# Sample-token layout in the window stores and sample attention, full-height low-part score matmuls, and rebalanced engine work in the attention phase

A Trainium2 kernel in Tile, reviewed for correctness before it was run.

## The reference

~~~python
import math
import jax, jax.numpy as jnp
from jax import lax
import numpy as np
D_MODEL = 1024
BATCH = 1
SEQ = 512
DEPTH = 1
DEC_BATCH = 8
DEC_SEQ = 8
PAST_LEN = 1024
PAGE_SIZE = 128
H_RET = 8
DK_RET = 64
DV_RET = 64
D_RET = H_RET * DV_RET
RET_CHUNK = 128
H_ATT = 8
HD_ATT = 64
D_ATT = H_ATT * HD_ATT
BRANCHES = ((128, 1), (512, 4), (2048, 16))
MAX_WINDOW = 2048
Q_BLOCK = 128
D_MIX = D_RET + D_ATT
D_IN = 2 * H_RET * DK_RET + 2 * D_RET + 3 * D_ATT
D_FF = 2816
CONV_W = 3
EPS = 1e-6
kernel_name = 'hybrid_retention_dilated_attn_convffn_step'
def _rmsnorm(x, w):
    xf = x.astype(jnp.float32)
    y = xf * lax.rsqrt(jnp.mean(xf * xf, axis=-1, keepdims=True) + EPS)
    return (y * w.astype(jnp.float32)).astype(x.dtype)
def _retention(q, k, v, s0):
    B, T = q.shape[0], q.shape[1]
    C = math.gcd(T, RET_CHUNK)
    nc = T // C
    lg = jnp.log1p(-jnp.exp2(-5.0 - jnp.arange(H_RET, dtype=jnp.float32)))
    i = jnp.arange(C, dtype=jnp.float32)
    diff = i[:, None] - i[None, :]
    intra = jnp.where(diff >= 0, jnp.exp(lg[:, None, None] * jnp.maximum(diff, 0.0)), 0.0)
    q_dec = jnp.exp(lg[None, :] * (i[:, None] + 1.0))[None, :, :, None]
    k_dec = jnp.exp(lg[None, :] * (C - 1.0 - i[:, None]))[None, :, :, None]
    c_dec = jnp.exp(lg * C)[None, :, None, None]
    def to_chunks(a):
        return a.astype(jnp.float32).reshape(B, nc, C, H_RET, a.shape[-1]).swapaxes(0, 1)
    qc = to_chunks(q)
    kc = to_chunks(k) * (DK_RET ** -0.5)
    vc = to_chunks(v)
    def step(S, inp):
        qi, ki, vi = inp
        sc = jnp.einsum('bihd,bjhd->bhij', qi, ki) * intra
        o = jnp.einsum('bhij,bjhe->bihe', sc, vi) + jnp.einsum('bihd,bhde->bihe', qi, S) * q_dec
        S = S * c_dec + jnp.einsum('bjhd,bjhe->bhde', ki * k_dec, vi)
        return S, o
    S, o = lax.scan(step, s0.astype(jnp.float32), (qc, kc, vc))
    o = o.swapaxes(0, 1).reshape(B, T, H_RET, DV_RET)
    return o, S
def _dilated_attention(q, q_pos, k_all, v_all, k_start):
    slopes = jnp.exp2(-8.0 * jnp.arange(1, H_ATT + 1, dtype=jnp.float32) / H_ATT)
    qf = q.astype(jnp.float32) * (HD_ATT ** -0.5)
    ms, dens, nums = [], [], []
    for window, dil in BRANCHES:
        dist = dil * jnp.arange(window // dil + 1, dtype=jnp.int32)
        local = q_pos[:, None] - dist[None, :] - k_start
        valid = local >= 0
        idx = jnp.maximum(local, 0)
        kg = k_all[:, idx].astype(jnp.float32)
        vg = v_all[:, idx].astype(jnp.float32)
        s = jnp.einsum('bqhd,bqnhd->bhqn', qf, kg) - slopes[:, None, None] * dist.astype(jnp.float32)
        s = jnp.where(valid, s, -jnp.inf)
        m = jnp.max(s, axis=-1)
        p = jnp.exp(s - m[..., None])
        ms.append(m)
        dens.append(jnp.sum(p, axis=-1))
        nums.append(jnp.einsum('bhqn,bqnhd->bqhd', p, vg))
    M = ms[0]
    for m in ms[1:]:
        M = jnp.maximum(M, m)
    num = 0.0
    den = 0.0
    for m, dn, nm in zip(ms, dens, nums):
        sc = jnp.exp(m - M)
        num = num + nm * sc.transpose(0, 2, 1)[..., None]
        den = den + dn * sc
    return num / den.transpose(0, 2, 1)[..., None]
def _layer(x, ret_s0, win_k, win_v, conv_s0, pos0, norm1_w, w_in, ret_gn_w, ret_gn_b, w_out,
           norm2_w, w_up, conv_w, conv_b, w_down):
    B, T = x.shape[0], x.shape[1]
    h = _rmsnorm(x, norm1_w)
    proj = h @ w_in
    sizes = (H_RET * DK_RET, H_RET * DK_RET, D_RET, D_RET, D_ATT, D_ATT, D_ATT)
    points = [sum(sizes[:j]) for j in range(1, len(sizes))]
    rq, rk, rv, rg, aq, ak, av = jnp.split(proj, points, axis=-1)
    ro, ret_s = _retention(rq.reshape(B, T, H_RET, DK_RET), rk.reshape(B, T, H_RET, DK_RET),
                           rv.reshape(B, T, H_RET, DV_RET), ret_s0)
    mu = jnp.mean(ro, axis=-1, keepdims=True)
    var = jnp.mean(jnp.square(ro - mu), axis=-1, keepdims=True)
    ro = ((ro - mu) * lax.rsqrt(var + EPS)).reshape(B, T, D_RET)
    ro = ro * ret_gn_w.astype(jnp.float32) + ret_gn_b.astype(jnp.float32)
    ro = jax.nn.silu(rg.astype(jnp.float32)) * ro
    ak = ak.reshape(B, T, H_ATT, HD_ATT)
    av = av.reshape(B, T, H_ATT, HD_ATT)
    k_all = jnp.concatenate([win_k.astype(ak.dtype), ak], axis=1)
    v_all = jnp.concatenate([win_v.astype(av.dtype), av], axis=1)
    k_start = pos0 - win_k.shape[1]
    qb = math.gcd(T, Q_BLOCK)
    nb = T // qb
    q_blocks = aq.reshape(B, nb, qb, H_ATT, HD_ATT).swapaxes(0, 1)
    pos_blocks = (pos0 + jnp.arange(T, dtype=jnp.int32)).reshape(nb, qb)
    ao = lax.map(lambda blk: _dilated_attention(blk[0], blk[1], k_all, v_all, k_start),
                 (q_blocks, pos_blocks))
    ao = ao.swapaxes(0, 1).reshape(B, T, D_ATT)
    keep = min(MAX_WINDOW, k_all.shape[1])
    x = x + jnp.concatenate([ro, ao], axis=-1).astype(x.dtype) @ w_out
    h = _rmsnorm(x, norm2_w)
    ua, ub = jnp.split(h @ w_up, [D_FF], axis=-1)
    buf = jnp.concatenate([conv_s0.astype(ua.dtype), ua], axis=1)
    conv = conv_b
    for j in range(CONV_W):
        conv = conv + buf[:, j:j + T] * conv_w[j]
    x = x + (jax.nn.silu(conv) * ub) @ w_down
    return (x, ret_s.astype(ret_s0.dtype), k_all[:, -keep:], v_all[:, -keep:], buf[:, -(CONV_W - 1):])
def setup_inputs(seed: int = 0) -> dict:
    key = jax.random.key(seed)
    ks = jax.random.split(key, 20)
    win_rows = min(MAX_WINDOW, PAST_LEN)
    nrm = jax.random.normal
    f32 = jnp.float32
    return {
        'x_prompt': nrm(ks[0], (BATCH, SEQ, D_MODEL), f32),
        'x_sample': nrm(ks[1], (DEC_BATCH, DEC_SEQ, D_MODEL), f32),
        'state_ret': 0.5 * nrm(ks[2], (DEC_BATCH, H_RET, DK_RET, DV_RET), f32),
        'cache_win_k': nrm(ks[3], (DEC_BATCH, win_rows, H_ATT, HD_ATT), f32),
        'cache_win_v': nrm(ks[4], (DEC_BATCH, win_rows, H_ATT, HD_ATT), f32),
        'state_conv': nrm(ks[5], (DEC_BATCH, CONV_W - 1, D_FF), f32),
        'norm1_w': 1.0 + 0.02 * nrm(ks[6], (D_MODEL,), f32),
        'w_in': nrm(ks[7], (D_MODEL, D_IN), f32) * D_MODEL ** -0.5,
        'ret_gn_w': 1.0 + 0.02 * nrm(ks[8], (D_RET,), f32),
        'ret_gn_b': 0.02 * nrm(ks[9], (D_RET,), f32),
        'w_out': nrm(ks[10], (D_MIX, D_MODEL), f32) * D_MIX ** -0.5,
        'norm2_w': 1.0 + 0.02 * nrm(ks[11], (D_MODEL,), f32),
        'w_up': nrm(ks[12], (D_MODEL, 2 * D_FF), f32) * D_MODEL ** -0.5,
        'conv_w': nrm(ks[13], (CONV_W, D_FF), f32) * CONV_W ** -0.5,
        'conv_b': 0.02 * nrm(ks[14], (D_FF,), f32),
        'w_down': nrm(ks[15], (D_FF, D_MODEL), f32) * D_FF ** -0.5,
        'normf_w': 1.0 + 0.02 * nrm(ks[16], (D_MODEL,), f32),
    }
def reference(x_prompt, x_sample, state_ret, cache_win_k, cache_win_v, state_conv, norm1_w, w_in,
              ret_gn_w, ret_gn_b, w_out, norm2_w, w_up, conv_w, conv_b, w_down, normf_w):
    weights = (norm1_w, w_in, ret_gn_w, ret_gn_b, w_out, norm2_w, w_up, conv_w, conv_b, w_down)
    b = x_prompt.shape[0]
    zero_ret = jnp.zeros((b, H_RET, DK_RET, DV_RET), x_prompt.dtype)
    empty_kv = jnp.zeros((b, 0, H_ATT, HD_ATT), x_prompt.dtype)
    zero_conv = jnp.zeros((b, CONV_W - 1, D_FF), x_prompt.dtype)
    hp, hs = x_prompt, x_sample
    for _ in range(DEPTH):
        hp, ret_p, wk_p, wv_p, conv_p = _layer(hp, zero_ret, empty_kv, empty_kv, zero_conv, 0, *weights)
        hs, ret_s, wk_s, wv_s, conv_s = _layer(hs, state_ret, cache_win_k, cache_win_v, state_conv,
                                               PAST_LEN, *weights)
    y_prompt = _rmsnorm(hp, normf_w)
    y_sample = _rmsnorm(hs, normf_w)
    return (y_prompt, y_sample, ret_p, ret_s, wk_p, wv_p, wk_s, wv_s, conv_p, conv_s)
_drawn_inputs = setup_inputs
def setup_inputs(seed=0):
    import zlib
    import numpy as np
    out = dict(_drawn_inputs(seed))
    spreads = {}
    factors = {'ret_gn_w': 6.819, 'ret_gn_b': 6.786, 'norm2_w': 2.755, 'conv_b': 5.992, 'normf_w': 2.864}
    for name, (base, spread) in spreads.items():
        noise = np.random.default_rng([zlib.crc32(name.encode()), seed]).standard_normal(out[name].shape)
        drawn = base * np.exp(spread * noise) if base else spread * noise
        out[name] = __import__('jax').numpy.asarray(drawn.astype(out[name].dtype))
    for name, factor in factors.items():
        out[name] = (out[name] * factor).astype(out[name].dtype)
    return out
~~~

## The kernel before

This version passed the check below.

Parts that the change does not touch are left out, as marked.

~~~python
import math
from contextlib import ExitStack
import numpy as np
import concourse.bass as bass
import concourse.tile as tile
from concourse import mybir
from concourse._compat import with_exitstack
F32 = mybir.dt.float32
F32R = mybir.dt.float32r
I32 = mybir.dt.int32
AF = mybir.ActivationFunctionType
OP = mybir.AluOpType
AX = mybir.AxisListType
PSUM = bass.MemoryType.PSUM
P = 128
D = 1024
NP = 512
NS = 64
T = NP + NS
H2 = T // 2
B = 8
TS = 8
PAST = 1024
H = 8
DH = 64
DFF = 2816
NF = DFF // P
KD = D // P
KEYS = 768
SK = KEYS + TS
EPS = 1e-6
C0 = 224
def _constants():
# ... lines 34 to 36 left out
    pos = np.concatenate([np.arange(NP), np.tile(np.arange(TS), B)])
# ... lines 38 to 123 left out
def decoder_step(ctx, tc, a):
# ... lines 125 to 127 left out
    cst = ctx.enter_context(tc.tile_pool(name="cst", bufs=1))
    wp = ctx.enter_context(tc.tile_pool(name="wp", bufs=3))
    big = ctx.enter_context(tc.tile_pool(name="big", bufs=2))
    psd = ctx.enter_context(tc.tile_pool(name="psd", bufs=2, space=PSUM))
    psm = []
    def mtile():
        return psm[0].tile([P, 512], F32, name="m", tag="m")
# ... lines 135 to 141 left out
    def dtile():
        return psd.tile([P, 1024], F32, name="d", tag="d")
# ... lines 144 to 148 left out
    IN_ORDER = [4 * sec + hp for hp in range(4) for sec in (1, 2, 0)]
# ... lines 150 to 155 left out
    NFH = 11
# ... lines 157 to 170 left out
    def w_load_part(i, c0, c1):
        _, w, m, k0, k1 = chunks[i]
        if i not in raw:
            raw[i] = wp.tile([P, 8, P], F32, name="wraw", tag="wraw", bufs=3)
        c1 = min(c1, k1 - k0)
        sp.dma_start(raw[i][:, c0:c1], wsrc(w, m, k0 + c0, k0 + c1))
    def w_split_hi(i, c0=0, c1=None):
        if i >= len(chunks) or i in split and c0 == 0:
            return
        if i not in split:
            split[i] = [wp.tile([P, 8, P], F32R, name="whi", tag="whi", bufs=2), None]
        c = slice(c0, c1 or chunks[i][4] - chunks[i][3])
        act.activation(split[i][0][:, c], raw[i][:, c], AF.Copy)
    def w_split_lo(i, c0=0, c1=None):
        if i >= len(chunks) or split[i][1] is not None and c0 == 0:
            return
        if split[i][1] is None:
            split[i][1] = wp.tile([P, 8, P], F32R, name="wlo", tag="wlo", bufs=2)
# ... lines 189 to 198 left out
    def w_next(key):
# ... lines 200 to 203 left out
        return i, split.pop(i)
    def dense(ps, key, xhi, xlo, k0, k1, first, last, rows=None, made=None):
        i, (hi, lo) = w_next(key)
        w_split_hi(i + 1)
# ... lines 208 to 222 left out
    ident = cst.tile([P, P], F32, name="ident")
    small = cst.tile([P, 128 + 64 + 8 + 16 + 40 + 40 + 8 + 128], F32, name="small")
# ... lines 225 to 238 left out
    vec = cst.tile([P, 112], F32, name="vec")
# ... lines 240 to 242 left out
    xT = cst.tile([P, KD, T], F32, name="xT")
    rstd_b = cst.tile([P, T], F32, name="rstd_b")
    stat = cst.tile([P, 40], F32, name="stat")
    def rows_of(j):
        return (P, slice(j * P, (j + 1) * P)) if j < 4 else (NS, slice(NP, T))
    def rsqrt_steps(dst, v, t):
        dve.tensor_scalar(dst.bitcast(I32), v.bitcast(I32), -0.5, 1597463007.0, op0=OP.mult, op1=OP.add)
        for _ in range(3):
# ... lines 251 to 253 left out
            dve.scalar_tensor_tensor(dst, t, 1.5, dst, op0=OP.add, op1=OP.mult)
    def rsqrt(dst, v, t):
        for _ in rsqrt_steps(dst, v, t):
            pass
    def rstd_cols(dst, ss, n):
        dve.tensor_scalar(ss, ss, 1.0 / n, EPS, op0=OP.mult, op1=OP.add)
        rsqrt(dst, ss, stat[:, 35:40])
    def row_broadcast(dst, cols):
        p1, p2 = mtile(), mtile()
        for j in range(5):
# ... lines 264 to 271 left out
    xhi = big.tile([P, KD, T], F32R, name="bhi", tag="bhi", bufs=1)
    xlo = big.tile([P, KD, T], F32R, name="blo", tag="blo", bufs=1)
    xhis, xlos = [xhi[:, k] for k in range(KD)], [xlo[:, k] for k in range(KD)]
    ldx = ctx.enter_context(ExitStack())
    ld = ldx.enter_context(tc.tile_pool(name="ld", bufs=1, reuse_waits="tile"))
    psxx = ctx.enter_context(ExitStack())
    psx = psxx.enter_context(tc.tile_pool(name="psx", bufs=2, space=PSUM, reuse_waits="tile"))
    xn = ld.tile([P, 5, D], F32, name="xn")
    vrows = ld.tile([P, P], F32, name="vrows")
# ... lines 281 to 300 left out
    junk = ld.tile([P, 512], F32, name="junk")
    junk2 = ld.tile([P, 512], F32, name="junk2")
    def squares(j, h, eng):
        r, _ = rows_of(j)
        x = xn[:r, j, h * 512:(h + 1) * 512]
# ... lines 306 to 311 left out
    def load_kdec(hp):
        kds[hp] = cst.tile([P, T], F32, name="kdec", tag="kdec", bufs=1)
# ... lines 314 to 320 left out
    def xt_tile():
        return psx.tile([P, 1024], F32, name="px", tag="px")
# ... lines 323 to 334 left out
    def x_tiles():
# ... lines 336 to 338 left out
        for k in range(KD):
# ... lines 340 to 346 left out
            yield 560.0, 200.0 if k % 2 == 0 else 1000.0
        while len(free) < KD:
            yield None
        dve.tensor_add(ss, ss, ss_b)
        dve.tensor_scalar(ss, ss, 1.0 / D, EPS, op0=OP.mult, op1=OP.add)
        yield from rsqrt_steps(rstd, ss, stat[:, 35:40])
        yield 0.0, 2000.0
        ps = xt_tile()
        for j in range(5):
            r, s = rows_of(j)
            pe.transpose(ps[:, s], rstd[:r, j:j + 1].to_broadcast([r, P]), ident[:r, :r])
        pe.transpose(ps[:, 640:752], vrows[:112], ident[:112, :112])
        act.copy(rstd_b, ps[:, :T])
        scaled.append(1)
        dve.tensor_copy(vec[:, KD:], ps[:, 640 + KD:752])
        yield 550.0, 1500.0
# ... lines 363 to 370 left out
    def in_first():
# ... lines 372 to 375 left out
        for _, _, i, k in steps:
            while k not in split_k or (i, k // 4) not in wk:
                yield None
            hi, lo = split[i]
            for wt, x in ((hi, xhis), (hi, xlos), (lo, xhis)):
                for s in range(2):
                    pe.matmul(ps[i][:, C0 + s * H2:C0 + (s + 1) * H2], wt[:, k], x[k][:, s * H2:(s + 1) * H2],
                              start=k == 0 and wt is hi and x is xhis, stop=k == KD - 1 and wt is lo)
            if k == KD - 1:
                state["use"] += 1
                split.pop(i)
                if i == 0:
                    w_split_hi(2)
                    w_split_lo(2)
            if i == 1 and k > 4:
                w_load(k - 1)
            yield 738.0, 0.0
        m = IN_ORDER[2]
        while len(free) < KD:
            yield None
        first[m] = xt_tile()
        yield from dense(first[m], ("in", m, 0), xhis, xlos, 0, KD, True, True)
    mg.add(x_tiles())
    mg.add(w_first(), None, 300.0)
# ... lines 400 to 404 left out
    mp = mid.enter_context(tc.tile_pool(name="mid", bufs=1, reuse_waits="tile"))
    roT = mp.tile([P, 4, T], F32, name="roT")
    aoT = mp.tile([P, 4, T], F32, name="aoT")
    atp = mid.enter_context(tc.tile_pool(name="atp", bufs=2, reuse_waits="tile"))
    qbs = []
    for i in range(2):
        t = atp.tile([P, B, 32], F32, name=f"qb{i}", bufs=1)
        pool.memset(t, 0.0)
        qbs.append(t)
    rpx = mid.enter_context(ExitStack())
    rp = rpx.enter_context(tc.tile_pool(name="ret", bufs=2, reuse_waits="tile"))
    def natural(src, dst):
        yield from room(2)
        p1, p2 = mtile(), mtile()
        for j in range(5):
            r, s = rows_of(j)
            pe.transpose((p1[:, s] if j < 4 else p2[:NS, :P]), src[:, s], ident)
        yield 550.0, 300.0
        act.copy(dst[:, 0:4], p1.rearrange("p (j c) -> p j c", j=4))
        dve.tensor_copy(dst[:NS, 4], p2[:NS, :P])
        give(2)
    def store_window(nat, which, hp):
        c = slice(hp * P, (hp + 1) * P)
        op_ = a[f"o_w{which}_p"].rearrange("a (j p) h d -> p (a j) (h d)", p=P)[:, :, c]
        sp.dma_start(op_, nat[:, 0:4])
        os_ = a[f"o_w{which}_s"]
        for b in range(B):
            sp.dma_start(os_[b, PAST:PAST + TS].rearrange("t h d -> t (h d)")[:, c], nat[b * TS:(b + 1) * TS, 4])
    copies = []
    for which in "kv":
        for b in range(B):
            copies.append((a[f"o_w{which}_s"][b, :PAST].rearrange("t h d -> t (h d)"),
                           a[f"cache_win_{which}"][b].rearrange("t h d -> t (h d)")))
    def keep_rows():
        if copies:
            act.dma_start(*copies.pop(0))
    evac = []
    R, A, ready, ret_done = {}, {}, set(), [0]
    def in_post(m, ps):
        sec, hp = m // 4, m % 4
        y = tok(ps)
        if sec == 3:
            t = atp.tile([P, T], F32, name="t3", tag="t6", bufs=1)
# ... lines 448 to 450 left out
            yield 0.0, 1700.0
            while ret_done[0] <= hp:
                yield None
            (dve if hp == 3 else pool).tensor_tensor(roT[:, hp], roT[:, hp], t, op=OP.mult)
            ready.add(hp)
        elif sec < 4:
            while sec == 1 and hp not in kready:
                yield None
            r = R.setdefault(hp, {})
            t = rp.tile([P, T], F32, name=f"r{sec}", tag=f"r{sec}", bufs=2)
            dve.tensor_mul(t, y, kds.pop(hp) if sec == 1 else rstd_b)
            if m in first:
                evac.append(m)
            while not psm:
                yield None
            yield 0.0, 700.0
            if sec in (1, 2):
                n = rp.tile([P, 5, P], F32, name=f"n{sec}", tag=f"n{sec}", bufs=2)
                yield from natural(t, n)
                r["kv"[sec - 1]] = n
            if sec == 1 and hp < 3:
                mg.add(load_kdec(hp + 1))
            r[sec] = t
        else:
            r = A.setdefault(hp, {})
            t = atp.tile([P, T], F32, name=f"t{sec}", tag=f"t{sec}", bufs=1 if sec == 6 else 2)
            if sec == 4:
                dve.scalar_tensor_tensor(t, y, -(DH ** -0.5), rstd_b, op0=OP.mult, op1=OP.mult)
                yield 0.0, 2300.0
                for h2, q in halves():
                    pool.tensor_copy(qbs[hp % 2][q, :, h2 * TS:(h2 + 1) * TS],
                                     t[q, NP:].rearrange("p (b t) -> p b t", b=B))
            else:
                dve.tensor_mul(t, y, rstd_b)
                yield 0.0, 1700.0
                n = atp.tile([P, 5, P], F32, name=f"n{sec}", tag=f"n{sec}", bufs=1 if sec == 5 else 2)
                yield from natural(t, n)
                if sec == 6:
                    r["v"] = n
            r[sec] = t
            if sec > 4:
                yield 0.0, 3100.0
                store_window(n, "k" if sec == 5 else "v", hp)
    def in_proj():
        for m in IN_ORDER:
            sec, hp = m // 4, m % 4
            if m in first:
                ps = first[m]
            else:
                while hp > 1 and (sec < 3 and ret_done[0] < hp - 1 or sec > 3 and used.get(hp - 2, 0) < 6):
                    yield None
                ps = dtile()
                for c in dense(ps, ("in", m, 0), xhis, xlos, 0, KD, True, True):
                    yield c
                    if m == IN_ORDER[-1]:
                        last_in.append(1)
            mg.add(in_post(m, ps))
            if sec == 2 and hp > 0:
                keep_rows()
            if m in first:
                yield 0.0, 801.0
    sbds, s0s, qms = [], [], []
    for lst, shape, nme in ((sbds, [P, 3, P], "sbd"), (s0s, [P, B, P], "s0"), (qms, [P, B, NS], "qm")):
        t = rp.tile(shape, F32, name=nme, bufs=1)
        pool.memset(t, 0.0)
        lst.append(t)
    gst = []
    for i in range(2):
        t = rp.tile([P, 4, 10], F32, name=f"gst{i}", bufs=1)
        pool.memset(t, 1.0)
        gst.append(t)
    def retention():
        for hp in range(4):
            while not (hp in R and all(x in R[hp] for x in (0, 1, 2))):
                yield None
            r = R.pop(hp)
            qT, kT, kn, vn = r[0], r[1], r["k"], r["v"]
            sbd, s0, qm = sbds[0], s0s[0], qms[0]
            for h2, q in halves():
                sp.dma_start(s0[q, :, q], a["state_ret"].rearrange("b (hp h2) d e -> h2 hp d b e", h2=2)[h2, hp])
            dst = bass.AP(tensor=qm.tensor, offset=qm.offset, ap=[list(qm.ap[0]), [NS + TS, B], [1, TS]])
            pool.tensor_copy(dst, qT[:, NP:].rearrange("p (b t) -> p b t", b=B))
            vm = rp.tile([NS, 2, B, DH], F32, name="vm", tag="vm", bufs=1)
            pool.tensor_tensor(vm, vn[:NS, 4].rearrange("p (h e) -> p h e", h=2).unsqueeze(2)
                               .to_broadcast([NS, 2, B, DH]),
                               onehot[:NS, None, :, None].to_broadcast([NS, 2, B, DH]), op=OP.mult)
            at = rp.tile([P, 2, 4, P], F32, name="at", tag="at", bufs=1)
            yield from room(2)
            sc = [mtile() for _ in halves()]
            for c in range(4):
                _, s = rows_of(c)
                for h2, q in halves():
                    pe.matmul(sc[h2][:, s], kT[q, s], qT[q, s], start=True, stop=True)
                if c % 2:
                    yield 4 * 216.0, 400.0 * (c // 2)
# ... lines 546 to 549 left out
            ats = rp.tile([NS, 2, NS], F32, name="ats", tag="ats", bufs=1)
            for h2, q in halves():
                ps = mtile()
                pe.matmul(ps[:NS, :NS], kT[q, NP:], qT[q, NP:], start=True, stop=True)
                dve.tensor_mul(ats[:, h2], ps[:NS, :NS], smask[:NS])
            yield 2 * 216.0, 0.0
# ... lines 556 to 565 left out
            st = rp.tile([P, DH], F32, name="st", tag="st", bufs=2)
# ... lines 567 to 571 left out
            for c in range(4):
                _, s = rows_of(c)
                if c:
                    pe.matmul(o1[:, s], qT[:, s], sbd[:, c - 1], start=False, stop=False, skip_group_check=True)
                for h2, q in halves():
                    pe.matmul(o1[:, c * P + h2 * 64:c * P + h2 * 64 + 64], at[:, h2, c], vn[:, c, q],
                              start=c == 0 and h2 == 0, stop=True, skip_group_check=True)
                if c % 2:
                    yield 5 * 216.0, 0.0
            sp.dma_start(a["o_ret_p"].rearrange("a h d e -> (a h d) e")[hp * P:(hp + 1) * P], st)
            o2 = mtile()
            for n, b in enumerate((0, 4, 1, 5, 2, 6, 3, 7)):
                g = b // 4 * 32
                pe.matmul(o2[g:g + 32, :P], qm[:, b, g:g + 32], s0[:, b], start=n < 2, stop=False, skip_group_check=True,
                          tile_position=(0, g))
            for h2, q in halves():
                pe.matmul(o2[:NS, q], ats[:, h2], vn[:NS, 4, q], start=False, stop=h2 == 1, skip_group_check=True)
            yield 6 * 216.0, 0.0
            g = gst[hp % 2]
            cen = rp.tile([P, 10, DH], F32, name="cen", tag="cen", bufs=1)
            sq = rp.tile([P, 10, DH], F32, name="gsq", tag="gsq", bufs=1)
            parts = ((P, 0, 8, o1), (NS, 8, 10, o2))
            for r_, n0, n1_, ps in parts:
                dve.tensor_reduce(g[:r_, 0, n0:n1_], ps[:r_, :(n1_ - n0) * DH].rearrange("p (n e) -> p n e", e=DH),
                                  axis=AX.X, op=OP.add)
            dve.tensor_scalar(g[:, 0], g[:, 0], 1.0 / DH, None, op0=OP.mult)
            yield 0.0, 0.0
            for r_, n0, n1_, ps in parts:
                dve.tensor_sub(cen[:r_, n0:n1_], ps[:r_, :(n1_ - n0) * DH].rearrange("p (n e) -> p n e", e=DH),
                               g[:r_, 0, n0:n1_].unsqueeze(2).to_broadcast([r_, n1_ - n0, DH]))
                give(1)
                pool.tensor_tensor(sq[:r_, n0:n1_], cen[:r_, n0:n1_], cen[:r_, n0:n1_], op=OP.mult)
            yield 0.0, 1700.0
            for r_, n0, n1_, ps in parts:
                dve.tensor_reduce(g[:r_, 1, n0:n1_], sq[:r_, n0:n1_], axis=AX.X, op=OP.add)
            g1, g2, g3 = g[:, 1], g[:, 2], g[:, 3]
            hq = slice(2 * hp, 2 * hp + 2)
            dve.tensor_mul(g1.rearrange("p (j h) -> p j h", h=2), g1.rearrange("p (j h) -> p j h", h=2),
                           g2tab[:, :, hq])
# ... lines 611 to 620 left out
            for h2, q in halves():
                pe.matmul(ps[q], kn[:NS, 4, q], vm[:, h2], start=True, stop=True)
            yield 1000.0, 200.0
            sn = rp.tile([P, B, DH], F32, name="sn", tag="sn", bufs=1)
# ... lines 625 to 629 left out
            yield from room(2)
            p1, p2 = mtile(), mtile()
            for c in range(4):
                pe.transpose(p1[:, c * P:(c + 1) * P], cen[:, 2 * c:2 * c + 2].rearrange("p n e -> p (n e)"), ident)
            pe.transpose(p2[:, :NS], cen[:NS, 8:10].rearrange("p n e -> p (n e)"), ident[:NS, :NS])
            yield 550.0, 100.0
            act.activation(roT[:, hp, :NP], p1, AF.Identity, scale=gnw[:, hp:hp + 1], bias=gnb[:, hp:hp + 1])
            act.activation(roT[:, hp, NP:], p2[:, :NS], AF.Identity, scale=gnw[:, hp:hp + 1], bias=gnb[:, hp:hp + 1])
            give(2)
            yield 0.0, 0.0
            sp.dma_start(a["o_ret_s"].rearrange("b (hp x) d e -> hp (x d) b e", x=2)[hp], sn)
            ret_done[0] += 1
    half, used = {}, {}
    pbs, O, flying = {}, {}, {"p": 0, "s": 0}
    def load_bias(hp):
        for h2 in range(2):
            pbs[2 * hp + h2] = atp.tile([P, 512], F32, name="pb", tag="pb", bufs=2)
            sp.dma_start(pbs[2 * hp + h2], a["c_pbias"][2 * hp + h2])
    def attn_unit(hp, i):
        n = (i + 1) * P
        S, PT = [], []
        if i:
            q_ = A[hp][4][:, i * P:(i + 1) * P]
            qa = [kvb[0].tile([P, P], F32R, name=f"qa{h2}", tag=f"qa{h2}", bufs=2) for h2 in range(2)]
            ql = kvb[0].tile([P, P], F32R, name="ql", tag="ql", bufs=2)
            for h2, q in halves():
                act.copy(qa[h2][q], q_[q])
                act.copy(qa[h2][other(h2)], q_[q])
            yield 0.0, 1000.0
            for h2, q in halves():
                dve.tensor_sub(ql[q], q_[q], f32(qa[h2][q]))
            yield 0.0, 500.0
        yield from room(2)
        pss = [mtile() for _ in halves()]
        if i == 0:
            for h2, q in halves():
                pe.matmul(pss[h2][:, :n], A[hp][4][q, :P], A[hp][5][q, :n], start=True, stop=True)
        else:
            for h2 in range(2):
                pe.matmul(pss[h2][:, :n], qa[h2], kk[hp][h2][:, :n], start=True, stop=False)
            for h2, q in halves():
                pe.matmul(pss[h2][:, :n], ql[q], kk[hp][h2][q, :n], start=False, stop=True)
        for ps in pss:
            S.append((ps, atp.tile([P, 512], F32, name="s", tag="s", bufs=4),
                      atp.tile([P, 4], F32, name="sc", tag="sc", bufs=8)))
        scored[hp] = scored.get(hp, 0) + 1
        yield 2 * (i + 1) * 110.0, 100.0
        for h2, (ps, s, c) in enumerate(S):
            dve.tensor_tensor_reduce(out=s[:, :n], in0=ps[:, :n], in1=pbs[2 * hp + h2][:, 512 - n:], scale=1.0,
                                     scalar=3e38, op0=OP.add, op1=OP.min, accum_out=c[:, 0:1])
        give(2)
        if i == 3 and hp < 3:
            load_bias(hp + 1)
        yield 0.0, n + 300.0
        for ps, s, c in S:
            act.activation(s[:, :n], s[:, :n], AF.Exp, bias=c[:, 0:1], scale=-1.0, accum_out=c[:, 1:2])
        yield 0.0, 600.0
        for ps, s, c in S:
            dve.reciprocal(c[:, 2:3], c[:, 1:2])
        for ps, s, c in S:
            pool.tensor_scalar(s[:, :n], s[:, :n], c[:, 2:3], 1.0, op0=OP.mult, op1=OP.mult)
        yield 0.0, 2.5 * n + 300.0
        yield from room(2)
        for ps, s, c in S:
            ps = mtile()
            for j in range(i + 1):
                pe.transpose(ps[:, j * P:(j + 1) * P], s[:, j * P:(j + 1) * P], ident)
            PT.append((ps, atp.tile([P, 4, P], F32, name="pt", tag="pt", bufs=3)))
        yield 2 * (i + 1) * 110.0, 100.0
        for h2, (ps, pt) in enumerate(PT):
            (dve.tensor_copy if h2 else act.copy)(pt[:, :i + 1].rearrange("p j q -> p (j q)"), ps[:, :n])
        give(2)
        yield 0.0, n + 400.0
        if hp not in O:
            yield from room(1)
            O[hp] = [mtile(), 0]
# ... lines 706 to 710 left out
        used[hp] = used.get(hp, 0) + 1
        O[hp][1] += 1
        if O[hp][1] == 4:
            act.copy(aoT[:, hp, :NP], o_ps)
            give(1)
            half[hp] = half.get(hp, 0) + 1
            if half[hp] == 3:
                ready.add(4 + hp)
        flying["p"] -= 1
    kk, scored = {}, {}
    def k_split(hp):
        k_ = A[hp][5]
        kk[hp] = []
        for h2, q in halves():
            ka = kvb[0].tile([P, NP], F32R, name="ka1", bufs=1) if h2 else \
                cst.tile([P, T], F32R, name="kdec", tag="kdec", bufs=1)
            act.copy(ka[q, :NP], k_[q, :NP])
            yield 0.0, 600.0
            dve.tensor_sub(ka[other(h2), :NP], k_[q, :NP], f32(ka[q, :NP]))
            kk[hp].append(ka)
    def other(h2):
        return slice(64 - h2 * 64, 128 - h2 * 64)
    def attn_prompt():
        load_bias(0)
        for hp in range(4):
            while not (hp in A and all(x in A[hp] for x in (4, 5, 6))) or not kvb or hp and scored.get(hp - 1) != 4:
                yield None
            yield from k_split(hp)
            for i in range(4):
                while flying["p"] > 1:
                    yield None
                flying["p"] += 1
                mg.add(attn_unit(hp, i))
                yield 0.0, 2500.0, 2 * (i + 1) * 430.0
    kvb = []
    SW = SK + NS
    def attn_sample():
        K, V, KT, SB = {}, {}, {}, {}
        units = [(hp, g) for hp in range(4) for g in range(2)]
        def load(u, x, which):
            hp, g = units[u]
            c = a["cache_win_" + which][4 * g + x]
            t = (atp if which == "k" else kvb[0]).tile([P, 6, P], F32, name=which + "c", tag=which + "c",
                                                   bufs=3 if which == "k" else 6)
            cols = slice(hp * P, (hp + 1) * P)
            sp.dma_start(t[:, 2:6], c[512:].rearrange("(j p) h d -> p j (h d)", p=P)[:, :, cols])
            for j in range(2):
                sp.dma_start(t[:, j], c[256 * j:256 * (j + 1)].rearrange("(m u) h d -> m u (h d)", u=16)[:, 0:8, cols])
            return t
        def load_bias(hp):
            SB[hp] = kvb[0].tile([P, SK], F32, name="sb", tag="sb", bufs=1)
            sp.dma_start(SB[hp], a["c_sbias"][hp])
        def keys(u, x):
            hp, g = units[u]
            b = 4 * g + x
            kt = kvb[0].tile([P, SK], F32, name="kt", tag="kt", bufs=5)
            for w in range(2):
                ps = mtile()
                for j in range(3):
                    pe.transpose(ps[:, j * P:(j + 1) * P], K[u, x][:, 3 * w + j], ident)
                (act.copy if w else dve.tensor_copy)(kt[:, w * 384:w * 384 + 384], ps[:, :384])
            del K[u, x]
            KT[u, x] = kt
        def unit(u):
            hp, g = units[u]
            ps = dtile()
            for n0, n1_ in ((0, 512), (512, SK)):
                for x in range(4):
                    pe.matmul(ps[x * 32:(x + 1) * 32, n0:n1_], qbs[hp % 2][:, 4 * g + x], KT[u, x][:, n0:n1_],
                              start=True, stop=True, tile_position=(0, x * 32))
            for x in range(4):
                del KT[u, x]
            yield 1500.0, 600.0
            s = kvb[0].tile([P, SW], F32, name="ss", tag="ss", bufs=2)
            c = kvb[0].tile([P, 4], F32, name="ssc", tag="ssc", bufs=2)
            dve.tensor_tensor_reduce(out=s[:, :SK], in0=ps[:, :SK], in1=SB[hp], scale=1.0, scalar=3e38, op0=OP.add,
                                     op1=OP.min, accum_out=c[:, 0:1])
            if g == 1 and hp < 3:
                load_bias(hp + 1)
            yield 0.0, 700.0
            act.activation(s[:, :SK], s[:, :SK], AF.Exp, bias=c[:, 0:1], scale=-1.0, accum_out=c[:, 1:2])
            yield 0.0, 2000.0
            dve.reciprocal(c[:, 2:3], c[:, 1:2])
            dve.tensor_scalar(s[:, :SK], s[:, :SK], c[:, 2:3], None, op0=OP.mult)
            dve.tensor_tensor(s[:, SK:].rearrange("p (b t) -> p b t", b=B),
                              s[:, None, KEYS:SK].to_broadcast([P, B, TS]),
                              mine[:, g, :, None].to_broadcast([P, B, TS]), op=OP.mult)
            yield 0.0, 1100.0
            ps = dtile()
            for j in range(6):
                pe.transpose(ps[:, j * P:(j + 1) * P], s[:, j * P:(j + 1) * P], ident)
            pe.transpose(ps[:NS, KEYS:KEYS + P], s[:, SK:], ident)
            yield 770.0, 200.0
            pt = kvb[0].tile([P, 7, P], F32, name="spt", tag="spt", bufs=1)
            dve.tensor_copy(pt[:, :3].rearrange("p j q -> p (j q)"), ps[:, :384])
            act.copy(pt[:, 3:6].rearrange("p j q -> p (j q)"), ps[:, 384:KEYS])
            act.copy(pt[:NS, 6], ps[:NS, KEYS:KEYS + P])
            yield 0.0, 2200.0
            yield from room(1)
            ps = mtile()
            for j in range(7):
                for x in range(4):
                    n, v = (P, V[u, x][:, j]) if j < 6 else (NS, A[hp]["v"][:NS, 4])
                    pe.matmul(ps[x * 32:(x + 1) * 32, :P], pt[:n, j, x * 32:(x + 1) * 32], v, start=j == 0, stop=j == 6,
                              tile_position=(0, x * 32))
                if j == 3:
                    yield 900.0, 0.0
            for x in range(4):
                del V[u, x]
            yield 800.0, 600.0
            used[hp] = used.get(hp, 0) + 1
            ob = kvb[0].tile([P, P], F32, name="ob", tag="ob", bufs=2)
            act.copy(ob, ps[:, :P])
            give(1)
            flying["s"] -= 1
            yield 0.0, 1200.0
            yield from room(1)
            ps = mtile()
            pe.transpose(ps[:, :P], ob, ident)
            yield 110.0, 0.0
            for h2, q in halves():
                dve.tensor_copy(aoT[q, hp, NP + g * 32:NP + (g + 1) * 32].rearrange("p (b t) -> p b t", b=4),
                                ps[q, :P].rearrange("p (b x) -> p b x", b=4)[:, :, h2 * TS:(h2 + 1) * TS])
            give(1)
            half[hp] = half.get(hp, 0) + 1
            if half[hp] == 3:
                ready.add(4 + hp)
        loaded = {"k": 0, "v": 0}
        def ahead(n, which):
            while loaded[which] < min(n, 32):
                u, x = divmod(loaded[which], 4)
                (K if which == "k" else V)[u, x] = load(u, x, which)
                loaded[which] += 1
        while 3 not in R:
            yield None
        ahead(3, "k")
        while not kvb:
            yield None
        load_bias(0)
        for u in range(8):
            hp, g = units[u]
            for x in range(4):
                yield from room(2)
                keys(u, x)
                give(2)
                yield 660.0, 1600.0
                ahead(4 * u + x + 4, "k")
                while len(V) > 5:
                    yield None
                ahead(4 * u + x + 1, "v")
            while not (hp in A and all(y in A[hp] for y in (4, 5, 6))) or flying["s"] > 1:
                yield None
            for x in range(4):
                b = 4 * g + x
                pool.tensor_copy(KT[u, x][:, KEYS:], A[hp][5][:, NP + b * TS:NP + (b + 1) * TS])
            flying["s"] += 1
            mg.add(unit(u), None, 600.0)
            yield 0.0, 1000.0, 4100.0
    last_in = []
    mg.add(in_proj(), 130.0e3)
    mg.add(attn_prompt(), 32.7e3)
    fin_ret = []
    def ret_all():
        yield from retention()
        fin_ret.append(1)
    mg.add(ret_all())
    mg.add(attn_sample(), 59.6e3)
    mg.run(lambda: len(evac) == 3)
    psxx.close()
    psm.append(ctx.enter_context(tc.tile_pool(name="psm", bufs=4, space=PSUM, reuse_waits="tile")))
    mg.run(lambda: fin_ret)
    rpx.close()
    kvx = mid.enter_context(ExitStack())
    kvb.append(kvx.enter_context(tc.tile_pool(name="kv", bufs=2, reuse_waits="tile")))
    MIX = [4, 5, 6, 7, 0, 1, 2, 3]
    def mix_split():
        for n, k in enumerate(MIX):
            while k not in ready or len(last_in) <= n:
                yield None
            src = roT[:, k] if k < 4 else aoT[:, k - 4]
            (dve.tensor_copy if n % 2 else act.copy)(xhi[:, n], src)
            yield 0.0, 500.0
            dve.tensor_sub(xlo[:, n], src, f32(xhi[:, n]))
    mg.add(mix_split())
    mg.run()
    mid.close()
    fp = ctx.enter_context(tc.tile_pool(name="ffn", bufs=1, reuse_waits="tile"))
    hhi = fp.tile([P, KD, T], F32R, name="hhi")
    hlo = fp.tile([P, KD, T], F32R, name="hlo")
    hhis, hlos = [hhi[:, k] for k in range(KD)], [hlo[:, k] for k in range(KD)]
    acc = fp.tile([P, T], F32, name="acc")
    csT = fp.tile([P, NF, 16], F32, name="csT")
    cout = fp.tile([P, 18, NF], F32, name="cout")
    nfw = fp.tile([P, D], F32, name="nfw")
    UE = NP + 2 + B * (TS + 2)
    ss2 = stat[:, 10:15]
    begun = set()
    def sum_squares(m, norm):
        if norm not in begun:
            begun.add(norm)
            act.activation(acc, xT[:, m], AF.Square)
            return
        sq = fp.tile([P, T], F32, name="sq", tag="sq", bufs=2)
        act.activation(sq, xT[:, m], AF.Square)
        pool.tensor_tensor(acc, acc, sq, op=OP.add)
    def token_sums(dst, x):
        dve.memset(dst, 1.0)
        ps = mtile()
        for j in range(5):
            r, s = rows_of(j)
            pe.matmul(ps[:r, j:j + 1], x[:, s], ones[:, 0:1], start=True, stop=True)
        dve.tensor_copy(dst[:, 0:4], ps[:, 0:4])
        dve.tensor_copy(dst[:NS, 4:5], ps[:NS, 4:5])
    def conv_state_in():
        csn = fp.tile([88, 4, P], F32, name="csn", tag="co", bufs=1)
        sp.dma_start(csn, a["state_conv"].rearrange("b j (f p) -> (b j f) p", p=P).rearrange("(g r) p -> r g p", g=4))
        yield 0.0, 25000.0
        ps = mtile()
        for g in range(4):
            pe.transpose(ps[:, g * 88:(g + 1) * 88], csn[:, g], ident[:88, :88])
        dve.tensor_copy(csT.rearrange("p f j -> p j f"), ps[:, :352].rearrange("p (j f) -> p j f", f=NF))
        cs_made.append(1)
        yield 440.0, 4300.0
    h_made, norm2_made, cs_made, up_made, rows_made = set(), [], [], [], set()
    def norm2():
        token_sums(ss2, acc)
        rstd_cols(stat[:, 20:25], ss2, D)
        yield 2200.0, 3700.0
        row_broadcast(rstd_b, stat[:, 20:25])
        norm2_made.append(1)
        yield 550.0, 100.0
    def out_proj():
        for m in range(KD):
            ps = dtile()
            yield from dense(ps, ("out", m, 0), xhis, xlos, 0, KD, True, True, MIX)
            mg.add(out_post(m, ps))
        yield 0.0, 200.0
    def out_post(m, ps):
# ... lines 949 to 953 left out
            yield 0.0, 100.0
            dve.scalar_tensor_tensor(hlo[:, m], xT[:, m], n2[:, m:m + 1], f32(hhi[:, m]), op0=OP.mult,
                                     op1=OP.subtract)
            sum_squares(m, 2)
# ... lines 958 to 964 left out
    for i in range(2):
        u = fp.tile([P, UE], F32, name=f"ue{i}")
# ... lines 967 to 980 left out
    def up_post(f, pa, pb, done, ghi, glo, made):
# ... lines 982 to 989 left out
        c = fp.tile([P, UE], F32, name="cv", tag="cv", bufs=2)
# ... lines 991 to 1001 left out
        g = fp.tile([P, T], F32, name="g", tag="g", bufs=2)
# ... lines 1003 to 1015 left out
    def conv_state_out():
        co = fp.tile([88, 5, P], F32, name="co", tag="co", bufs=1)
# ... lines 1018 to 1040 left out
    def g_tiles(which):
        t = big.tile([P, KD, T], F32R, name="b" + which, tag="b" + which, bufs=1)
        u = fp.tile([P, NFH - KD, T], F32R, name="g" + which, tag="g" + which)
# ... lines 1044 to 1080 left out
    def last_norm(c, tiles, ps, pn, yn):
# ... lines 1082 to 1086 left out
        sq = fp.tile([P, T], F32, name="sq", tag="sq", bufs=2)
# ... lines 1088 to 1121 left out
    def feed_forward():
        yn = None
        for half in range(2):
# ... lines 1125 to 1127 left out
            if half == 1:
                mg.add(conv_state_out(), None, 5900.0)
                act.activation(stat[:, 39:40], ones[:, 0:1], AF.Sqrt)
                yn = fp.tile([P, 5, D], F32, name="yn")
# ... lines 1132 to 1148 left out
_INS = ['x_prompt', 'x_sample', 'state_ret', 'cache_win_k', 'cache_win_v', 'state_conv', 'norm1_w', 'w_in',
        'ret_gn_w', 'ret_gn_b', 'w_out', 'norm2_w', 'w_up', 'conv_w', 'conv_b', 'w_down', 'normf_w']
_OUTS = [('o_y_p', (1, 512, 1024)), ('o_y_s', (8, 8, 1024)), ('o_ret_p', (1, 8, 64, 64)),
# ... lines 1152 to 1154 left out
def kernel(**inputs):
# ... lines 1156 to 1162 left out
    for name, x in given.items():
        arrays[f"in_{name}_dram"] = x
        args[name] = nc.dram_tensor(f"in_{name}_dram", x.shape, mybir.dt.from_np(x.dtype), kind="ExternalInput").ap()
    for i, (name, shape) in enumerate(_OUTS):
        args[name] = nc.dram_tensor(f"out_{i}_dram", shape, F32, kind="ExternalOutput").ap()
# ... lines 1168 to 1172 left out
~~~

## The change

The change puts the 64 sample rows of K and V in the upper half of the natural-layout tile, and the sample part of each window store is now one DMA instead of eight. The last value matmul of sample attention then runs on all 128 rows, with zeroed value rows below. The low-part query matmul in prompt attention also becomes full height, using two persistent zero-padded tiles in place of a rotating one. V-cache loads move to the GpSimd queue, half of the softmax scaling moves to VectorE, and new keys are appended as soon as they exist.

~~~diff
--- before.py
+++ after.py
@@ -412,25 +412,25 @@
         pool.memset(t, 0.0)
         qbs.append(t)
     rpx = mid.enter_context(ExitStack())
     rp = rpx.enter_context(tc.tile_pool(name="ret", bufs=2, reuse_waits="tile"))
-    def natural(src, dst):
+    UP = slice(NS, P)
+    def natural(src, dst, rows):
         yield from room(2)
         p1, p2 = mtile(), mtile()
-        for j in range(5):
-            r, s = rows_of(j)
-            pe.transpose((p1[:, s] if j < 4 else p2[:NS, :P]), src[:, s], ident)
+        for j in range(4):
+            pe.transpose(p1[:, j * P:(j + 1) * P], src[:, j * P:(j + 1) * P], ident)
+        pe.transpose(p2[:, :P], src[:, T - P:], ident)
         yield 550.0, 300.0
         act.copy(dst[:, 0:4], p1.rearrange("p (j c) -> p j c", j=4))
-        dve.tensor_copy(dst[:NS, 4], p2[:NS, :P])
+        dve.tensor_copy(dst[rows, 4], p2[UP, :P])
         give(2)
     def store_window(nat, which, hp):
         c = slice(hp * P, (hp + 1) * P)
         op_ = a[f"o_w{which}_p"].rearrange("a (j p) h d -> p (a j) (h d)", p=P)[:, :, c]
         sp.dma_start(op_, nat[:, 0:4])
         os_ = a[f"o_w{which}_s"]
-        for b in range(B):
-            sp.dma_start(os_[b, PAST:PAST + TS].rearrange("t h d -> t (h d)")[:, c], nat[b * TS:(b + 1) * TS, 4])
+        sp.dma_start(os_[:, PAST:PAST + TS].rearrange("b t h d -> b t (h d)")[:, :, c], nat[NS:, 4])
     copies = []
     for which in "kv":
         for b in range(B):
             copies.append((a[f"o_w{which}_s"][b, :PAST].rearrange("t h d -> t (h d)"),
@@ -465,9 +465,9 @@
                 yield None
             yield 0.0, 700.0
             if sec in (1, 2):
                 n = rp.tile([P, 5, P], F32, name=f"n{sec}", tag=f"n{sec}", bufs=2)
-                yield from natural(t, n)
+                yield from natural(t, n, slice(0, NS))
                 r["kv"[sec - 1]] = n
             if sec == 1 and hp < 3:
                 mg.add(load_kdec(hp + 1))
             r[sec] = t
@@ -483,9 +483,11 @@
             else:
                 dve.tensor_mul(t, y, rstd_b)
                 yield 0.0, 1700.0
                 n = atp.tile([P, 5, P], F32, name=f"n{sec}", tag=f"n{sec}", bufs=1 if sec == 5 else 2)
-                yield from natural(t, n)
+                if sec == 6:
+                    pool.memset(n[:NS, 4], 0.0)
+                yield from natural(t, n, UP)
                 if sec == 6:
                     r["v"] = n
             r[sec] = t
             if sec > 4:
@@ -639,9 +641,9 @@
             yield 0.0, 0.0
             sp.dma_start(a["o_ret_s"].rearrange("b (hp x) d e -> hp (x d) b e", x=2)[hp], sn)
             ret_done[0] += 1
     half, used = {}, {}
-    pbs, O, flying = {}, {}, {"p": 0, "s": 0}
+    pbs, O, flying = {}, {}, {"p": 0, "s": 0, "ql": 0}
     def load_bias(hp):
         for h2 in range(2):
             pbs[2 * hp + h2] = atp.tile([P, 512], F32, name="pb", tag="pb", bufs=2)
             sp.dma_start(pbs[2 * hp + h2], a["c_pbias"][2 * hp + h2])
@@ -650,15 +652,17 @@
         S, PT = [], []
         if i:
             q_ = A[hp][4][:, i * P:(i + 1) * P]
             qa = [kvb[0].tile([P, P], F32R, name=f"qa{h2}", tag=f"qa{h2}", bufs=2) for h2 in range(2)]
-            ql = kvb[0].tile([P, P], F32R, name="ql", tag="ql", bufs=2)
+            while flying["ql"]:
+                yield None
+            flying["ql"] = 1
             for h2, q in halves():
                 act.copy(qa[h2][q], q_[q])
                 act.copy(qa[h2][other(h2)], q_[q])
             yield 0.0, 1000.0
             for h2, q in halves():
-                dve.tensor_sub(ql[q], q_[q], f32(qa[h2][q]))
+                dve.tensor_sub(qls[h2][q], q_[q], f32(qa[h2][q]))
             yield 0.0, 500.0
         yield from room(2)
         pss = [mtile() for _ in halves()]
         if i == 0:
@@ -667,9 +671,10 @@
         else:
             for h2 in range(2):
                 pe.matmul(pss[h2][:, :n], qa[h2], kk[hp][h2][:, :n], start=True, stop=False)
             for h2, q in halves():
-                pe.matmul(pss[h2][:, :n], ql[q], kk[hp][h2][q, :n], start=False, stop=True)
+                pe.matmul(pss[h2][:, :n], qls[h2], kk[hp][h2][:, :n], start=False, stop=True)
+            flying["ql"] = 0
         for ps in pss:
             S.append((ps, atp.tile([P, 512], F32, name="s", tag="s", bufs=4),
                       atp.tile([P, 4], F32, name="sc", tag="sc", bufs=8)))
         scored[hp] = scored.get(hp, 0) + 1
@@ -685,11 +690,11 @@
             act.activation(s[:, :n], s[:, :n], AF.Exp, bias=c[:, 0:1], scale=-1.0, accum_out=c[:, 1:2])
         yield 0.0, 600.0
         for ps, s, c in S:
             dve.reciprocal(c[:, 2:3], c[:, 1:2])
-        for ps, s, c in S:
-            pool.tensor_scalar(s[:, :n], s[:, :n], c[:, 2:3], 1.0, op0=OP.mult, op1=OP.mult)
-        yield 0.0, 2.5 * n + 300.0
+        for eng, (ps, s, c) in zip((pool, dve), S):
+            eng.tensor_scalar(s[:, :n], s[:, :n], c[:, 2:3], 1.0, op0=OP.mult, op1=OP.mult)
+        yield 0.0, 1.25 * n + 500.0
         yield from room(2)
         for ps, s, c in S:
             ps = mtile()
             for j in range(i + 1):
@@ -716,9 +721,9 @@
             half[hp] = half.get(hp, 0) + 1
             if half[hp] == 3:
                 ready.add(4 + hp)
         flying["p"] -= 1
-    kk, scored = {}, {}
+    kk, scored, qls = {}, {}, []
     def k_split(hp):
         k_ = A[hp][5]
         kk[hp] = []
         for h2, q in halves():
@@ -752,11 +757,12 @@
             c = a["cache_win_" + which][4 * g + x]
             t = (atp if which == "k" else kvb[0]).tile([P, 6, P], F32, name=which + "c", tag=which + "c",
                                                    bufs=3 if which == "k" else 6)
             cols = slice(hp * P, (hp + 1) * P)
-            sp.dma_start(t[:, 2:6], c[512:].rearrange("(j p) h d -> p j (h d)", p=P)[:, :, cols])
+            eng = sp if which == "k" else pool
+            eng.dma_start(t[:, 2:6], c[512:].rearrange("(j p) h d -> p j (h d)", p=P)[:, :, cols])
             for j in range(2):
-                sp.dma_start(t[:, j], c[256 * j:256 * (j + 1)].rearrange("(m u) h d -> m u (h d)", u=16)[:, 0:8, cols])
+                eng.dma_start(t[:, j], c[256 * j:256 * (j + 1)].rearrange("(m u) h d -> m u (h d)", u=16)[:, 0:8, cols])
             return t
         def load_bias(hp):
             SB[hp] = kvb[0].tile([P, SK], F32, name="sb", tag="sb", bufs=1)
             sp.dma_start(SB[hp], a["c_sbias"][hp])
@@ -770,8 +776,17 @@
                     pe.transpose(ps[:, j * P:(j + 1) * P], K[u, x][:, 3 * w + j], ident)
                 (act.copy if w else dve.tensor_copy)(kt[:, w * 384:w * 384 + 384], ps[:, :384])
             del K[u, x]
             KT[u, x] = kt
+            if hp in A and 5 in A[hp]:
+                new_keys(u, x)
+        early = set()
+        def new_keys(u, x):
+            hp, g = units[u]
+            b = 4 * g + x
+            if (u, x) not in early:
+                early.add((u, x))
+                pool.tensor_copy(KT[u, x][:, KEYS:], A[hp][5][:, NP + b * TS:NP + (b + 1) * TS])
         def unit(u):
             hp, g = units[u]
             ps = dtile()
             for n0, n1_ in ((0, 512), (512, SK)):
@@ -798,21 +813,20 @@
             yield 0.0, 1100.0
             ps = dtile()
             for j in range(6):
                 pe.transpose(ps[:, j * P:(j + 1) * P], s[:, j * P:(j + 1) * P], ident)
-            pe.transpose(ps[:NS, KEYS:KEYS + P], s[:, SK:], ident)
+            pe.transpose(ps[:, KEYS:KEYS + P], s[:, SW - P:], ident)
             yield 770.0, 200.0
             pt = kvb[0].tile([P, 7, P], F32, name="spt", tag="spt", bufs=1)
             dve.tensor_copy(pt[:, :3].rearrange("p j q -> p (j q)"), ps[:, :384])
-            act.copy(pt[:, 3:6].rearrange("p j q -> p (j q)"), ps[:, 384:KEYS])
-            act.copy(pt[:NS, 6], ps[:NS, KEYS:KEYS + P])
+            act.copy(pt[:, 3:7].rearrange("p j q -> p (j q)"), ps[:, 384:KEYS + P])
             yield 0.0, 2200.0
             yield from room(1)
             ps = mtile()
             for j in range(7):
                 for x in range(4):
-                    n, v = (P, V[u, x][:, j]) if j < 6 else (NS, A[hp]["v"][:NS, 4])
-                    pe.matmul(ps[x * 32:(x + 1) * 32, :P], pt[:n, j, x * 32:(x + 1) * 32], v, start=j == 0, stop=j == 6,
+                    v = V[u, x][:, j] if j < 6 else A[hp]["v"][:, 4]
+                    pe.matmul(ps[x * 32:(x + 1) * 32, :P], pt[:, j, x * 32:(x + 1) * 32], v, start=j == 0, stop=j == 6,
                               tile_position=(0, x * 32))
                 if j == 3:
                     yield 900.0, 0.0
             for x in range(4):
@@ -852,21 +866,20 @@
             for x in range(4):
                 yield from room(2)
                 keys(u, x)
                 give(2)
-                yield 660.0, 1600.0
+                yield 660.0, 1600.0, 1685.0
                 ahead(4 * u + x + 4, "k")
                 while len(V) > 5:
                     yield None
                 ahead(4 * u + x + 1, "v")
             while not (hp in A and all(y in A[hp] for y in (4, 5, 6))) or flying["s"] > 1:
                 yield None
             for x in range(4):
-                b = 4 * g + x
-                pool.tensor_copy(KT[u, x][:, KEYS:], A[hp][5][:, NP + b * TS:NP + (b + 1) * TS])
+                new_keys(u, x)
             flying["s"] += 1
             mg.add(unit(u), None, 600.0)
-            yield 0.0, 1000.0, 4100.0
+            yield 0.0, 1000.0
     last_in = []
     mg.add(in_proj(), 130.0e3)
     mg.add(attn_prompt(), 32.7e3)
     fin_ret = []
@@ -881,8 +894,11 @@
     mg.run(lambda: fin_ret)
     rpx.close()
     kvx = mid.enter_context(ExitStack())
     kvb.append(kvx.enter_context(tc.tile_pool(name="kv", bufs=2, reuse_waits="tile")))
+    for h2 in range(2):
+        qls.append(kvb[0].tile([P, P], F32R, name=f"ql{h2}", bufs=1))
+        pool.memset(f32(qls[h2][other(h2)]), 0.0)
     MIX = [4, 5, 6, 7, 0, 1, 2, 3]
     def mix_split():
         for n, k in enumerate(MIX):
             while k not in ready or len(last_in) <= n:
~~~

## The check

The check is the build for the chip, then a run in the instruction-level simulator with its race detector on. The run must end, and the outputs must be finite and agree with the reference within bounds. The ways it can end:

A. it passes
B. a data race: two accesses to the same memory (SBUF, PSUM or DRAM) that nothing orders, a PSUM bank conflict among them
C. a semaphore race: a wait that different increments can meet, or an increment or clear that is not ordered with a wait and can change what the wait sees
D. deadlock or hang: instructions wait on each other for ever, whether the build finds the cycle, the simulator stops, or the run times out
E. NaN or inf turns up in an output or on the way
F. wrong values: finite, but they differ from the reference by more than the check allows
G. a read of memory that was never written or still holds another tile's data, or an access out of bounds
H. the build refuses the kernel: no space, an operand or instruction that the hardware rules do not allow, or a check of the builder such as low-precision accumulation
I. the chip stops the program with an error

## The review, before the run

**Natural layout.** `pe.transpose(p2[:, :P], src[:, T - P:], ident)` takes columns 448 to 575. PSUM rows 64 to 127 therefore hold tokens 512 to 575, the sample tokens. `dve.tensor_copy(dst[rows, 4], p2[UP, :P])` reads exactly those rows.
- Sections 1 and 2 write rows 0 to 63, and retention still reads `kn[:NS, 4, q]` and `vn[:NS, 4, q]`. The move from partition 64 to 0 is 32-aligned, and the passing version already had cross-half writes such as `ka[other(h2), :NP]`.
- Sections 5 and 6 write rows 64 to 127. For section 5 the lower rows of slab 4 stay unwritten, but only `nat[NS:, 4]` is read. For section 6 they are zeroed by `pool.memset(n[:NS, 4], 0.0)`.

**Window store.** The destination is [8, 8, 128] and the source is [64, 128], both in b, t order. Unequal shapes with equal counts already passed in the cache load of `t[:, j]` from [16, 8, 128]. Rows 1024 to 1031 do not overlap the `[b, :PAST]` copies.

**`n6` slots.** There are two slots, and the memset is now the first write. For hp of 2 or more, `in_proj` waits on `used.get(hp - 2, 0) < 6`. All readers of the old tile are therefore emitted before the memset, and no slot cycle appears.

**Sample value product.** SW is 840, so `s[:, SW - P:]` is columns 712 to 839.
- The first 64 are finite, written probabilities, and they meet zeroed V rows. The last 64 are the masked new-key probabilities, and they meet rows 64 to 127 of `A[hp]["v"][:, 4]`.
- The transpose fills `ps[:, 768:896]`, inside the second bank of the 1024-wide tile.
- `pt[:, 3:7]` takes 512 columns from 384 to 896, so every row of `pt[:, 6]` is written.

**`qls`.** Each tile is 512 bytes per partition with one slot, 1024 in all. The old `ql` with two slots took the same, so SBUF use does not grow.
- The zero half is written once and the live half by `dve.tensor_sub(qls[h2][q], ...)`. The matmul reads all 128 rows, multiplying zero by the finite low part of K.
- `flying["ql"]` is set before the writes and cleared after both matmuls are emitted. The next unit's write then follows them in program order and gets the write-after-read wait.
- The holder needs only `room(2)`. At most two units fly, and the waiter holds no PSUM, so the lock cannot close a cycle.
- `qls` is filled before the next `mg.run`, and `attn_prompt` waits for `kvb`.

**New keys.** `KT[u, x] = kt` precedes `new_keys`, and `early` stops a second copy. A key that was not ready is added by the later loop, before `unit(u)` is queued. `A[hp][5]` is recycled only after six uses.

**V loads on GpSimd.** There is no cast and no transpose. The Trainium skill's DMA page allows plain loads from that queue, at the price of software descriptors kept in an SBUF carveout. Six live tiles at 768 runs each is 4608 descriptors per side, a moderate load. `while len(V) > 5` still keeps each load behind the emitted readers of its slot, so the Pool queue waits only on earlier work.

**Order of emission.** The third yield value was 660 × 4 + 4100 = 6740 per unit and is now 1685 × 4 = 6740. The pacing total is unchanged. Five `kt` slots can make a later copy wait for `unit(u)`, but that unit needs nothing from the waiting copy.

**Softmax scale.** One head goes to Pool and one to VectorE, on separate tiles. The arithmetic is the same.

**Least trust.** `pool.memset(f32(qls[h2][other(h2)]), 0.0)` writes a float32 view of a float32r tile that a float32r matmul then reads. Every other visible producer of such operands writes float32r directly. A builder rule on rounded producers might refuse this line. The value zero is exact, and no page or visible code shows such a rule. The GpSimd DMA path, which no visible line used before, comes second.

Chances: A 74%, B 4%, C 1%, D 5%, E 1%, F 3%, G 2%, H 9%, I 1%.

Forecast: A

## The result

The version passed the check. It also gave the right result on a Trainium2 chip.

## Which parts matter

Each of these was run through the same check:

- the change without its part at lines 802 to 814 (from `pe.transpose(ps[:NS, KEYS:KEYS + P], s[:, SK:], ident)`) of the kernel before: gave wrong values ("output 0 (1, 512, 1024): relative error 1.564e-06 (under 2e-2 is asked for); farthest at (0, 89, 764): -0.250238299369812 for -0.25021520256996155 / output 1 (8, 8, 1024): relative error 9.538e-02 (under 2e-2 is asked for); farthest at (7, 6, 702): 3.4986963272094727 for 2.146211862564087 / output 2 (1, 8, 64, 64): relative error 5.915e-07 (under 2e-2 is asked for); farthest at (0, 5, 15, 43): 7.300726413726807 for 7.300719738006592")

## Why

**Sample value product.** This is the place a run decides. The sample rows of V now sit in partitions 64 to 127 of slab 4: `dve.tensor_copy(dst[rows, 4], p2[UP, :P])` with `UP`. The probabilities must arrive in the same rows.

`SW` is 776 + 64 = 840, so `s[:, SW - P:]` is columns 712 to 839. After the transpose, rows 0 to 63 hold columns 712 to 775 and rows 64 to 127 hold the masked new-key columns 776 to 839. The upper rows meet the sample V rows.

The lower rows meet zeros from `pool.memset(n[:NS, 4], 0.0)`. Zero is needed there, not just a finite value. Columns 712 to 767 were already used by slab `j` = 5, and 768 to 775 are the unmasked copy of the new keys.

The run without lines 802 to 814 shows the coupling. The old form takes the masked probabilities in rows 0 to 63 and multiplies them by `A[hp]["v"][:NS, 4]`, which is now zero. Every new token's value is dropped while the softmax denominator still counts it. Output 1 came out with relative error 9.538e-02. Outputs 0 and 2 stayed at 1.564e-06 and 5.915e-07. The failure was finite, which fits a zeroed lower half. Leaving out the memset would read rows that this tile never wrote: the check would refuse the read (not run).

**Retention.** Sections 1 and 2 pass `slice(0, NS)`, so `kn[:NS, 4, q]` and `vn[:NS, 4, q]` keep their meaning. Passing `UP` there would make those reads touch unwritten rows (not run).

**Window store.** `nat[NS:, 4]` runs over 64 partitions in b, t order, and the destination view is `b t (h d)`. Section 5 never clears its lower half, and nothing visible reads it.

**Low-part queries.** Each `qls` tile has one half zeroed before the `mg.run` that can start an attention unit past `kvb`. The live half is rewritten by each unit with `i` above 0. Two units may be in flight, so `while flying["ql"]` keeps the second unit's `tensor_sub` behind the first unit's matmuls in program order. Tile then orders the write after the read. Without that lock, the second unit could overwrite the low parts before the first unit's matmuls were emitted (not run). In the code shown the lock closes no cycle: the waiter holds no PSUM, and the holder needs only `room(2)`.

**Slots.** For `hp` of 2 or more, `in_proj` waits before sections 4 to 6 until `used.get(hp - 2, 0)` reaches 6, from four prompt units and two sample units. The value readers of the old section 6 tile are therefore emitted before the new memset takes its slot. V loads stay behind `while len(V) > 5` with six buffers. `early` limits each new-key copy to one, always before `mg.add(unit(u), None, 600.0)`.

**What stays open.** No run isolates the `qls` lock, the move of V loads to GpSimd, or the split softmax scaling; those rest on reading and on the whole version passing. The low part is a small correction, so a 2e-2 bound is a weak test of it. The 1.564e-06 on output 0, in a run that kept the `qls` code, is better evidence. The outputs after output 2 are not in the printed report.

## On a chip

This version also gave the right result on a Trainium2 chip, though nothing printed here speaks of its timing or of repeated runs. The Trainium skill's SBUF page says GpSimd cannot write DMA descriptors while VectorE runs a two-port instruction, so the V loads now issued from `pool` can be delayed by VectorE work. How much that costs is shown by nothing here.

## The review in hindsight

The forecast of A was right. The step that the one printed run bears on is the arithmetic on the sample value product: 840 − 128 = 712, first 64 columns against zeroed V rows, last 64 against rows 64 to 127. The run with that part left out gave a wrong sample output, which fits the new tokens' values being multiplied by zero.

The review's least trusted line, `pool.memset(f32(qls[h2][other(h2)]), 0.0)`, was accepted by the builder, so the main fear behind the 9% on H did not come true.

One step is thinner than it looks. The first 64 probabilities are called "finite, written", which suggests finiteness is what matters. They are second copies of weights already used, plus the unmasked new keys, so finite non-zero V rows there would have added finite wrong terms. The zeros noted in the same sentence close this, but the reason was not spelled out. The GpSimd descriptor count was likewise called "a moderate load" without a figure for what the carveout holds.

## What to carry to other kernels

When a change moves rows to another half of a tile, treat the writer and every reader as one edit, and work out with numbers which operand row meets which. The run with the reader left in its old form gave finite wrong values in the sample output, while the two other outputs printed stayed right. When a contraction is widened to full height, check that the added rows are exactly zero on one side and finite and written on the other, since added rows may repeat terms already summed.
